# A change to a kernel

A Trainium2 kernel in raw Bass. Each change is traced through the code before it is run; then its result is given, and at the end why.

## The inputs

From the reference program:

~~~python
D_MODEL = 1024
BATCH = 1
SEQ = 1024
DEPTH = 1
D_MIX = D_MODEL
POOL_WIDTH = D_MIX // 4
POOL_WINDOWS = (2, 4, 8, 16)
N_POOL_GROUPS = len(POOL_WINDOWS)
POOL_GROUP_DIM = POOL_WIDTH // N_POOL_GROUPS
SSD_WIDTH = D_MIX - POOL_WIDTH
SSD_HEAD_DIM = 64
SSD_HEADS = SSD_WIDTH // SSD_HEAD_DIM
SSD_GROUPS = 4
SSD_HEADS_PER_GROUP = SSD_HEADS // SSD_GROUPS
SSD_STATE = 128
SSD_CONV = 4
SSD_CHUNK = 128
SSD_CONV_DIM = SSD_WIDTH + 2 * SSD_GROUPS * SSD_STATE
IN_PROJ_DIM = POOL_WIDTH + SSD_WIDTH + SSD_CONV_DIM + SSD_HEADS
N_EXPERT_GROUPS = 4
EXPERTS_PER_GROUP = 8
N_EXPERTS = N_EXPERT_GROUPS * EXPERTS_PER_GROUP
TOP_K = 2
EXPERT_FF = 512
MOE_BLOCK = 128
NORM_EPS = 1e-6
N_MIXERS = 4
HEAD_DIM = 64
N_Q_HEADS = D_MODEL // HEAD_DIM
N_KV_HEADS = 4
GQA_GROUP = N_Q_HEADS // N_KV_HEADS
ATTN_Q_DIM = N_Q_HEADS * HEAD_DIM
ATTN_KV_DIM = N_KV_HEADS * HEAD_DIM
ATTN_IN_DIM = ATTN_Q_DIM + 2 * ATTN_KV_DIM
SWA_WINDOW = 128
SWA_BLOCK = 128
MOBA_BLOCK = 256
def setup_inputs(seed=0):
    out = dict(first_inputs(seed))
    for name, value in second_inputs(seed + 1).items():
        if name != "x":
            out[name + "_2"] = value
    return out
def setup_inputs(seed=0):
    import zlib
    import numpy as np
    out = dict(_drawn_inputs(seed))
    spreads = {}
    factors = {'b_group': 6.06,
     'b_router': 4.984,
     'norm_mix_2': 5.799,
     'norm_ffn_2': 4.076,
     'swa_sinks_2': 31.464}
    for name, (base, spread) in spreads.items():
        noise = np.random.default_rng([zlib.crc32(name.encode()), seed]).standard_normal(out[name].shape)
        drawn = base * np.exp(spread * noise) if base else spread * noise
        out[name] = __import__('jax').numpy.asarray(drawn.astype(out[name].dtype))
    for name, factor in factors.items():
        out[name] = (out[name] * factor).astype(out[name].dtype)
    return out
~~~

## The kernel

This version passes the check below. Parts that the changes do not touch are left out, as marked.

~~~python
from contextlib import ExitStack, contextmanager
import concourse.bass as bass
from concourse import mybir
import numpy as np
ALU = mybir.AluOpType
ACT = mybir.ActivationFunctionType
AX = mybir.AxisListType
F32 = mybir.dt.float32
F32R = mybir.dt.float32r
I32 = mybir.dt.int32
P = 128
T = 1024
D = 1024
KT = D // P
NT = T // P
HALF = 512
POOL_T, SSD_T, CONV_T = 2, 6, 14
CONV = 4
HEADS, HD, GROUPS, STATE = 12, 64, 4, 128
# ... lines 20 to 22 left out
EG, EPG = 4, 8
NE = EG * EPG
FF = 512
TOK = 32
CT = P // TOK
NGRP = -(-(2 * T // TOK + NE - 1) // CT)
# ... lines 29 to 35 left out
EPS = 1e-6
# ... lines 37 to 49 left out
CONSTS = {}
# ... lines 51 to 56 left out
class Lane:
    def __init__(self, stage, key):
        self.stage, self.key = stage, key
        self.sem = stage.sem("n_" + key)
        self.count, self.i, self.per, self.base, self.loops = CREDIT, None, 0, 0, 0
    def start(self, eng):
        self.e = eng
        eng.sem_inc(self.sem, CREDIT)
        return eng
    def at(self):
        return self.count if self.i is None else self.i * self.per + self.count
    def __call__(self, ins, name=None):
        ins.then_inc(self.sem, 1)
# ... lines 70 to 73 left out
    def settle(self):
        self.e.wait_ge(self.sem, self.at())
# ... lines 76 to 80 left out
        self.per = self.stage.counts.get(key, 1)
# ... lines 82 to 86 left out
        self.stage.marks[key] = self.count - start
        self.count = start + trips * self.per
        self.per = 0
class Stage:
# ... lines 91 to 101 left out
    def sb(self, name, shape, dt=F32):
        return self.ctx.enter_context(self.nc.sbuf_tensor(f"{self.name}_{name}", shape, dt))
    def ps(self, name, shape, dt=F32):
        return self.ctx.enter_context(self.nc.psum_tensor(f"{self.name}_{name}", shape, dt))
    def sem(self, name):
        self.sems.append(self.ctx.enter_context(self.nc.semaphore(f"{self.name}_{name}")))
        return self.sems[-1]
    def block(self):
        return self.nc.Block()
    def wait(self, eng, lane, name, i=None):
        count, per, trips = self.counts.get((self.name, lane.key, name), (CREDIT + 1, 0, 0))
        if trips and i is None:
            i = trips - 1
        eng.wait_ge(lane.sem, count + per * i if trips and per else count)
class Steps:
    def __init__(self, st, lead, owner):
        self.lead, self.owner = lead, owner
        self.sem = {n: st.sem("s_" + n) for names in owner.values() for n in names}
    def start(self, e, eng):
        for n in self.owner[eng]:
            e.sem_inc(self.sem[n], self.lead)
    def done(self, ins, name):
        ins.then_inc(self.sem[name], 1)
    def skip(self, e, name):
        e.sem_inc(self.sem[name], 1)
    def wait(self, e, name, step):
        e.wait_ge(self.sem[name], step + (self.lead + 1))
class Gemm:
    def __init__(self, st, kt=KT, psum=True):
        self.st = st
        self.raw = st.sb("w_raw", [P, 2, kt * P])
        self.hi = st.sb("w_hi", [P, 2, kt * P], F32R)
        self.lo = st.sb("w_lo", [P, 2, kt * P], F32R)
        if psum:
            self.banks()
        self.s_loaded = [st.sem(f"w_loaded{b}") for b in range(2)]
        self.s_first, self.s_hi, self.s_split, self.s_mult, self.s_emptied = (
            st.sem(n) for n in ("w_first_hi", "w_hi", "w_split", "w_mult", "w_emptied"))
    def banks(self):
        self.acc = [self.st.ps(f"acc{b}", [P, T]) for b in range(2)]
    def load(self, sp, i, base, b, src, kt=KT):
        sp.wait_ge(self.s_split, 2 * i + (base + b + 1))
        sp.dma_start(self.raw[:, b, 0:kt * P], src).then_inc(self.s_loaded[b], 16)
    def split(self, pool, i, base, b, kt=KT):
        raw, hi, lo = (x[:, b, 0:kt * P] for x in (self.raw, self.hi, self.lo))
        pool.wait_ge(self.s_loaded[b], 16 * i + 16 * (base // 2 + 1))
        pool.wait_ge(self.s_mult, 2 * i + (base + b + 1))
        pool.nop(nofuse=True)
        pool.tensor_copy(hi, raw).then_inc(self.s_hi, 1)
        pool.wait_ge(self.s_hi, 2 * i + (base + b + 1))
        pool.tensor_tensor(lo, raw, hi.bitcast(F32), ALU.subtract).then_inc(self.s_split, 1)
    def first(self, sp=None, by=None, srcs=()):
        for b in range(2):
            if sp:
                sp.dma_start(self.raw[:, b, :], srcs[b]).then_inc(self.s_loaded[b], 16)
            if by:
                if b == 0:
                    by.sem_inc(self.s_split, 2)
                by.wait_ge(self.s_loaded[b], 16)
                by.nop(nofuse=True)
                by.tensor_copy(self.hi[:, b, :], self.raw[:, b, :]).then_inc(self.s_first, 1)
                by.wait_ge(self.s_first, b + 1)
                by.tensor_tensor(self.lo[:, b, :], self.raw[:, b, :], self.hi[:, b, :].bitcast(F32), ALU.subtract).then_inc(self.s_split, 1)
    def after_first(self, pool):
        pool.wait_ge(self.s_split, 4)
        pool.sem_inc(self.s_hi, 2)
    def mult(self, pe, i, base, b, xh, xl, kt=KT, hs=(0, HALF), before=None, to=None):
        pe.wait_ge(self.s_split, 2 * i + (base + b + 3))
        pe.wait_ge(self.s_emptied, 2 * i + (base + b + 1))
        for h in hs:
            o = self.acc[b][:, h:h + HALF] if to is None else self.acc[b][:, to:to + HALF]
            for k in range(kt):
                if before and h == hs[0]:
                    before(k)
                for t, (w, x) in enumerate(((self.hi, xh), (self.hi, xl), (self.lo, xh))):
                    m = pe.matmul(o, w[:, b, k * P:(k + 1) * P], x[:, k, h:h + HALF],
                                  start=(k == 0 and t == 0), stop=(k == kt - 1 and t == 2))
        m.then_inc(self.s_mult, 1)
    def ready(self, eng, i, base, b):
        eng.wait_ge(self.s_mult, 2 * i + (base + b + 3))
    def empty(self, ins):
        return ins.then_inc(self.s_emptied, 1)
    def emptied(self, eng, i, base, b):
        eng.wait_ge(self.s_emptied, 2 * i + (base + b + 3))
def tile_of(x, i, b=0, step=2):
    return x[:, bass.ds(step * i + b, 1), :].rearrange("p a t -> p (a t)")
class Kernel:
    def __init__(self, nc, ins, out, counts, marks):
        self.nc, self.ins, self.out, self.counts, self.marks = nc, ins, out, counts, marks
    def clear_sems(self, e):
        for s in self.done_sems:
            e.sem_clear(s)
    def stage(self, name):
        return Stage(self.nc, name, self.counts, self.marks)
    def build(self, upto=None):
        nc = self.nc
        with ExitStack() as ctx:
# ... lines 199 to 201 left out
            self.mod = sb("mod", [P, 48])
            self.x = sb("x_res", [P, KT, T])
            self.acc_sq = sb("acc_sq", [P, T])
            self.tables(sb)
            self.xt_dram = nc.dram_tensor("xt_scratch", (P, KT, T), F32).ap()
            self.h_dram = nc.dram_tensor("h_scratch", (T, D), F32).ap()
            self.y_dram = nc.dram_tensor("y_scratch", (NGRP * P, D), F32).ap()
            with nc.sbuf_tensor("xh_mix", [P, KT, T], F32R) as self.xh, nc.sbuf_tensor("xl_mix", [P, KT, T], F32R) as self.xl:
# ... lines 210 to 216 stand in the diff
                self.raw = self.weights.sb("raw", [P, RING, 2 * D])
                self.xg, self.idx = self.weights.sb("xg", [P, D]), self.weights.sb("idx", [P, 1], I32)
                self.s_w = [self.weights.sem(f"w{p}") for p in range(UT // 2)]
                self.s_idx, self.s_g = self.weights.sem("idx"), self.weights.sem("gathered")
                self.route()
                self.experts()
            self.xh = sb("xh", [P, KT, T], F32R)
            self.xl = sb("xl", [P, KT, T], F32R)
# ... lines 225 to 227 left out
    def col(self, name, k=0, n=1):
        a = COLS[name].start + k
        return self.cols[:, a:a + n]
    def const(self, name, rows=P):
        at = CONSTS[name]
        if at.start >= NEARLY:
            return self.late[0:rows, at.start - NEARLY:at.stop - NEARLY]
        return self.consts[0:rows, at]
    def rstd(self, st, sq_sum, total, rstd, name="rstd", after=None):
        def pe(e):
            after(e)
            for h in range(0, T, HALF):
                m = e.matmul(total[:, h:h + HALF], self.const("ones"), sq_sum[:, h:h + HALF], start=True, stop=True)
            st.pe(m, name + "_sum")
        def dve(e):
            st.wait(e, st.pe, name + "_sum")
            st.dve(e.tensor_scalar(rstd[:, :], total[:, :], 1.0 / D, EPS, ALU.mult, ALU.add))
            st.dve.settle()
            st.dve(e.reciprocal(rstd[:, :], rstd[:, :]), name + "_inv")
        def act(e):
            st.wait(e, st.dve, name + "_inv")
            st.act(e.activation(rstd[:, :], rstd[:, :], ACT.Sqrt), name)
        return pe, dve, act
    def scale_split(self, st, rstd, scale, shift, tmp, rstd_name):
        lanes = {0: st.dve, 1: st.dve if shift is not None else st.pool}
        def lo(e, k):
            st.wait(e, st.act, f"hi{k}")
            hi, out, t = self.xh[:, k, :].bitcast(F32), self.xl[:, k, :], tmp[:, k % 4, :]
            if shift is None:
                ins = e.tensor_tensor(out, t, hi, ALU.subtract)
            else:
                ins = e.scalar_tensor_tensor(out, t, shift[:, k:k + 1], hi, ALU.add, ALU.subtract)
            lanes[k % 2](ins, f"lo{k}")
        def dve(e):
            for k in range(KT + 1):
                if k < KT:
                    if k >= 4:
                        st.wait(e, lanes[k % 2], f"lo{k - 4}")
                    elif k == 0:
                        st.wait(e, st.act, rstd_name)
                    st.dve(e.scalar_tensor_tensor(tmp[:, k % 4, :], self.x[:, k, :], scale[:, k:k + 1], rstd[:, :],
                                                  ALU.mult, ALU.mult), f"scaled{k}")
                if k >= 1 and lanes[(k - 1) % 2] is st.dve:
                    lo(e, k - 1)
        def act(e):
            if shift is not None:
                st.wait(e, st.dve, "mod")
            for k in range(KT):
                st.wait(e, st.dve, f"scaled{k}")
                if shift is None:
                    st.act(e.activation(self.xh[:, k, :], tmp[:, k % 4, :], ACT.Copy), f"hi{k}")
                else:
                    st.act(e.activation(self.xh[:, k, :], tmp[:, k % 4, :], ACT.Identity, bias=shift[:, k:k + 1]), f"hi{k}")
        def pool(e):
            for k in range(1, KT, 2) if shift is None else ():
                lo(e, k)
        return dve, act, pool
    def sum_squares(self, st, sq, acc, ready, each=lambda e, k: None):
        def act(e):
            ready(e)
            for k in range(KT):
                if k >= 2:
                    st.wait(e, st.dve, f"sq_added{k - 2}")
                each(e, k)
                st.act(e.activation(sq[:, k % 2, :], self.x[:, k, :], ACT.Square), f"sq{k}")
        def dve(e, ks=range(KT)):
            for k in ks:
                st.wait(e, st.act, f"sq{k}")
                if k == 0:
                    st.dve(e.tensor_copy(acc[:, :], sq[:, 0, :]), "sq_added0")
                else:
                    st.dve.settle()
                    st.dve(e.tensor_tensor(acc[:, :], acc[:, :], sq[:, k % 2, :], ALU.add), f"sq_added{k}")
        return act, dve
    def modulation(self, st, wa, silu_c, s_wa, first, trips, per=3):
        s_ada = st.sem("ada")
# ... lines 304 to 307 left out
        def dve(e, i):
            for k in range(per):
                e.wait_ge(s_wa[k], 16 * i + 16)
                e.scalar_tensor_tensor(wa[k], wa[k], 1.0, silu_c[:, :], ALU.mult, ALU.mult,
                                       accum_out=self.mod[:, bass.ds(per * i + (first + k), 1)]).then_inc(s_ada, 1)
# ... lines 313 to 319 left out
            st.dve(e.tensor_scalar(self.mod[:, one], self.mod[:, one], 1.0, None, ALU.add), "mod")
        return load, dve, finish, s_ada
    def prepare(self):
        ins = self.ins
        with self.stage("prep") as st:
            xtok = st.sb("xtok", [P, 4, D])
            wa, silu_c = st.sb("wa", [P, 6, D]), st.sb("silu_c", [P, D])
            sq, acc, rstd, tmp = st.sb("sq", [P, 2, D]), st.sb("acc", [P, T]), st.sb("rstd", [P, T]), st.sb("tmp", [P, 4, T])
            turned = [st.ps(f"turned{b}", [P, D]) for b in range(2)]
            total = st.ps("total", [P, T])
            s_cols, s_c, s_out = st.sem("cols"), st.sem("c"), st.sem("xt_out")
            s_x, s_wa = [st.sem(f"x{b}") for b in range(4)], [st.sem(f"wa{b}") for b in range(6)]
            rstd_pe, rstd_dve, rstd_act = self.rstd(st, acc, total, rstd, after=lambda e: st.wait(e, st.dve, "sum3"))
            sc_dve, sc_act, sc_pool = self.scale_split(st, rstd, self.mod[:, 8:16], self.mod[:, 0:8], tmp, "rstd")
            ada_load, ada_dve, ada_finish, s_ada = self.modulation(st, [wa[:, k, :] for k in range(6)], silu_c, s_wa, 0, MOD_FIRST // 2, per=6)
            with st.block() as blk:
                @blk.sync
                def _(e):
                    e.dma_start(self.cols[:, :], ins["cols"]).then_inc(s_cols, 16)
                    e.dma_start(self.consts[:, :], ins["consts"][:, 0:NEARLY]).then_inc(s_cols, 16)
                    with e.Fori(0, NT // 4) as i:
                        for b in range(4):
                            st.wait(e, st.pe, f"turn{b}", i - 1)
                            e.dma_start(xtok[:, b, :], ins["x"][4 * i + b]).then_inc(s_x[b], 16)
# ... lines 344 to 350 left out
                def _(e):
                    st.pe.start(e)
                    e.wait_ge(s_cols, 32)
                    with st.pe.loop(NT // 4) as i:
                        for b in range(4):
                            e.wait_ge(s_x[b], 16 * i + 16)
                            st.wait(e, st.act, f"xt{(b - 2) % 4}", i if b >= 2 else i - 1)
                            for k in range(KT):
                                m = e.transpose(turned[b % 2][:, k * P:(k + 1) * P], xtok[:, b, k * P:(k + 1) * P], self.const("ident"))
                            st.pe(m, f"turn{b}")
                    rstd_pe(e)
# ... lines 362 to 378 left out
                def _(e):
# ... lines 380 to 382 left out
                    with st.dve.loop(NT // 4) as i:
                        for b in range(4):
                            st.wait(e, st.act, f"sq{b}", i)
# ... lines 386 to 395 left out
                def _(e):
                    st.pool.start(e)
                    sc_pool(e)
            self.done_sems = st.sems
    def mixer_in(self):
        ins, nc = self.ins, self.nc
        self.keep = ExitStack()
        sb = lambda n, s: self.keep.enter_context(nc.sbuf_tensor(n, s, F32))
        self.xbc = sb("xbc", [P, CONV_T, T])
        self.zs = self.x[:, 0:SSD_T, :]
# ... lines 406 to 409 left out
        with self.stage("in") as st:
# ... lines 411 to 429 left out
            with st.block() as blk:
                @blk.sync
                def _(e):
                    g.first(sp=e, srcs=[W[b] for b in range(2)])
                    e.dma_start(c_rows, ins["c_rows"]).then_inc(s_c, 16)
                    self.clear_sems(e)
                    with e.Fori(0, N_SILU + N_Z - 1) as i:
                        for b in range(2):
                            g.load(e, i, 2, b, W[2 * i + (2 + b)])
                        ada_load(e, i)
                    ada_load(e, N_SILU + N_Z - 1)
                    e.dma_start(wpool[:, :, :], ins["w_pool"]).then_inc(s_wp, 16)
                    for j, (b, base) in enumerate(TAIL):
                        g.load(e, 0, base, b, W[BD + j])
                @blk.gpsimd
                def _(e):
                    st.pool.start(e)
                    g.after_first(e)
                    with e.Fori(0, N_SILU + N_Z - 1) as i:
                        for b in range(2):
                            g.split(e, i, 2, b)
                    for b, base in TAIL:
                        g.split(e, 0, base, b)
# ... lines 453 to 487 left out
                def _(e):
# ... lines 489 to 528 left out
                    for j in range(POOL_T):
                        for h in range(2):
                            st.wait(e, st.pe, f"pool{j}{h}")
                            st.act(e.activation(self.xh[:, j, h * HALF:(h + 1) * HALF], mix[h][:, :], ACT.Copy,
                                                scale=self.col("pool_scale", j)), f"pool_hi{j}{h}")
                @blk.vector
                def _(e):
# ... lines 536 to 583 left out
                    for j in range(POOL_T):
# ... lines 585 to 597 left out
                        for half, src in ((0, s), (1, r)):
                            rows = slice(64 * half, 64 * half + 64)
                            first = self.consts[rows, CONSTS["pool_first"].start + 16 * j:CONSTS["pool_first"].start + 16 * j + 16]
                            inv = self.consts[rows, CONSTS["pool_inv"].start + j:CONSTS["pool_inv"].start + j + 1]
# ... lines 602 to 612 left out
    def ssd(self):
        ins, xbc = self.ins, self.xbc
        with self.stage("ssd") as st:
# ... lines 616 to 630 left out
            s_sel, s_fill, s_zeros, s_state0 = (st.sem(n) for n in ("sel", "fill", "zeros", "state0"))
# ... lines 632 to 639 left out
            steps = Steps(st, 4, {"pe": ("x_turned", "b_turned", "cb", "bc", "y", "states"),
# ... lines 641 to 643 left out
            done, wait = steps.done, steps.wait
# ... lines 645 to 650 left out
            with st.block() as blk:
                @blk.sync
                def _(e):
                    e.dma_start(sel[:, :], ins["sel"]).then_inc(s_sel, 16)
                    self.clear_sems(e)
                    e.wait_ge(s_zeros, 1)
                    with e.Fori(2 * T // P, NGRP) as i:
                        e.dma_start(self.y_dram[bass.ds(i * P, P), :].rearrange("p (a d) -> p a d", a=2), zeros.unsqueeze(1).to_broadcast([P, 2, HALF])).then_inc(s_fill, 16)
                    e.wait_ge(s_fill, 16 * (NGRP - 2 * T // P))
# ... lines 660 to 771 left out
                def _(e):
# ... lines 773 to 787 left out
                    def decay_cb(c, b):
                        wait(e, "exp_seg", c)
                        wait(e, "cbm", c)
                        done(e.tensor_tensor(groups(m[b], CH), groups(m[b], CH),
                                             heads(cbm, CH).unsqueeze(2).to_broadcast([P, GROUPS, HPG, CH]), ALU.mult), "m")
# ... lines 793 to 807 left out
                        if more:
                            x_dt(c + 1)
                    e.memset(state[:, :], 0.0).then_inc(s_state0, 1)
                    e.memset(zeros, 0.0).then_inc(s_zeros, 1)
                    e.wait_ge(s_state0, 1)
                    x_dt(0)
                    arguments(0, 0)
# ... lines 815 to 906 stand in the diff
                            g.split(e, i, 2, b)
                @blk.tensor
# ... lines 909 to 923 stand in the diff
                        else:
                            route(k - 1)
                    st.pe(route(KT - 1), "logits")
# ... lines 927 to 933 stand in the diff
                            st.wait(e, st.dve, f"added{k - 2}")
                        st.act(e.activation(sq[:, k % 2, :], x[:, k, :], ACT.Square), f"sq{k}")
                        e.dma_start(self.xt_dram[:, k, :], x[:, k, :]).then_inc(self.s_spill, 16)
                @blk.vector
# ... lines 938 to 950 stand in the diff
                        g.empty(e.scalar_tensor_tensor(x[:, k, :], g.acc[k % 2][:, :], self.mod[:, 16 + k:17 + k], x[:, k, :], ALU.mult, ALU.add))
                        st.wait(e, st.act, f"sq{k}")
                        st.dve.settle()
                        st.dve(e.tensor_tensor(acc[:, :], acc[:, :], sq[:, k % 2, :], ALU.add), f"added{k}")
                        if k == 0:
                            st.wait(e, st.pe, "shifted")
# ... lines 957 to 962 stand in the diff
        self.expert_of = sb("expert_of", [P, NTAB], I32)
        self.end_of = sb("end_of", [P, NE], I32)
        self.groups = sb("groups", [P, 1], I32)
        self.rows = sb("rows", [P, NGRP + 2], I32)
        self.w_route, self.b_route = sb("w_route", [P, KT, EG + NE]), sb("b_route", [P, EG + NE])
        self.lg = self.w_route[:, :, :].rearrange("p k r -> p (k r)")
    def route(self):
        ins, nc, x = self.ins, self.nc, self.x
        R, NB = EG + NE, NGRP + 2
        with self.stage("route") as st:
            htok = st.sb("htok", [P, 2, D])
            root = st.sb("root", [P, NT])
            self.late, s_late = st.sb("late", [P, NCONST - NEARLY]), st.sem("late")
            one_p = st.sb("one_p", [P, 2 * NT, P])
            turned = [st.ps(f"turned{b}", [P, D]) for b in range(2)]
            ranks, small = st.ps("ranks", [P, HALF]), st.ps("small", [P, HALF])
            s_h = [st.sem(f"h{b}") for b in range(2)]
            W = {}
            def buf(name, *shape):
                n = int(np.prod(shape))
# ... lines 983 to 994 left out
            with st.block() as blk:
                @blk.sync
                def _(e):
                    e.dma_start(self.late[:, :], ins["consts"][:, NEARLY:NCONST]).then_inc(s_late, 16)
                    for n in range(2 * NPAIR):
                        o, p = n // NPAIR, n % NPAIR
                        if o:
                            e.wait_ge(self.s_w[p], 16 * o)
                        e.dma_start(self.raw[:, n, :].rearrange("p (a d) -> p a d", a=2), self.expert_pair(o, p)).then_inc(self.s_w[p], 16)
                    e.wait_ge(self.s_spill, 16 * KT)
# ... lines 1005 to 1033 left out
                def _(e):
# ... lines 1035 to 1038 left out
                    st.wait(e, st.dve, "inv")
# ... lines 1040 to 1052 left out
                def _(e):
                    st.wait(e, st.dve, "rows")
                    e.tensor_copy(self.idx[:, :], self.rows[:, 0:1]).then_inc(self.s_idx, 1)
                    e.wait_ge(self.s_idx, 1)
                    for b in range(2):
                        e.wait_ge(s_h[b], 16 * (NT // 2) + 16)
                    e.nop(nofuse=True)
                    e.indirect_dma_start(out=self.xg[:, :], out_offset=None, in_=self.h_dram,
                                         in_offset=bass.IndirectOffsetOnAxis(ap=self.idx[:, 0:1], axis=0)).then_inc(self.s_g, 16)
                @blk.vector
                def _(e):
# ... lines 1064 to 1071 left out
                    def first_largest(v, n, onehot, most):
                        eq, low = buf(f"eq{n}", NT, n), buf("low", NT)
# ... lines 1074 to 1150 left out
                    do(e.tensor_copy(self.rows[:, :], small[:, NT:NT + NB]), "rows")
# ... lines 1152 to 1161 left out
        src, at = (self.ins["w13"], 2 * P * p) if p < KT // 2 else (self.ins["w2"], 2 * P * (p - KT // 2))
        return src[x, at:at + 2 * P, :].rearrange("(a p) d -> p a d", p=P)
    def experts(self):
# ... lines 1165 to 1169 left out
        with self.stage("moe") as st:
# ... lines 1171 to 1189 left out
            rows = lambda j: slice(TOK * j, TOK * (j + 1))
# ... lines 1191 to 1208 left out
            def copy_x(e, k, g):
                e.wait_ge(s_xturn, g + 1)
                scale, shift = self.mod[:, 32:40], self.mod[:, 24:32]
# ... lines 1212 to 1219 left out
            with st.block() as blk:
# ... lines 1221 to 1268 left out
                def _(e):
# ... lines 1270 to 1303 left out
                    def group(g, unit, first=False):
# ... lines 1305 to 1321 left out
                def _(e):
# ... lines 1323 to 1335 left out
                    def group(g, unit, first=False):
# ... lines 1337 to 1372 left out
                def _(e):
                    n = ngroups(e)
                    e.sem_inc(s_yout, 2)
                    def gated(v, u):
# ... lines 1377 to 1382 left out
                    def group(g, unit, first=False):
# ... lines 1384 to 1410 left out
    def middle(self):
        x, ins = self.x, self.ins
        self.keep = ExitStack()
# ... lines 1414 to 1416 left out
        with self.stage("mid") as st:
# ... lines 1418 to 1420 left out
            sq = st.sb("sq", [P, 2, KT * P])
            rows = [self.acc_sq[:, :].rearrange("p (r t) -> p r t", r=2), st.sb("rows1", [P, 2, HALF])]
# ... lines 1423 to 1426 left out
            sums, spread = st.ps("sums", [P, HALF]), st.ps("spread", [P, HALF])
# ... lines 1428 to 1432 left out
            with st.block() as blk:
                @blk.sync
                def _(e):
                    g.first(sp=e, srcs=[W[b] for b in range(2)])
                    with e.Fori(0, QKV // 2 - 1) as i:
                        for b in range(2):
                            g.load(e, i, 2, b, W[2 * i + (2 + b)])
                    with e.Fori(0, QKV // 2) as i:
                        for b in range(2):
                            g.load(e, i, QKV, b, W[2 * i + b])
# ... lines 1443 to 1522 left out
                def _(e):
                    st.act.start(e)
                    e.preload_act_table(ACT.Sqrt)
                    def scale(n):
# ... lines 1527 to 1569 left out
                def _(e):
# ... lines 1571 to 1573 left out
                    fw, gate = self.col("final_norm_w", 0, KT), self.mod[:, 40:48]
# ... lines 1575 to 1586 left out
                    def low(h, ks):
                        for k in ks:
                            st.wait(e, st.act, f"hi{h}{k}")
                            st.dve(e.scalar_tensor_tensor(self.xl[:, k, half(h)], x[:, k, half(h)], fold[:, k:k + 1],
                                                          self.xh[:, k, half(h)].bitcast(F32), ALU.mult, ALU.subtract), f"lo{h}{k}")
# ... lines 1592 to 1659 left out
    def attention(self):
        qkv, QT, G4 = self.qkv, Q_HEADS * HD // P, Q_HEADS // KV_HEADS
        K0, V0 = QT, QT + 2
        LEAD = 2 * KV_HEADS
        with self.stage("att") as st:
# ... lines 1665 to 1682 left out
            steps = Steps(st, LEAD, owner)
# ... lines 1684 to 1703 left out
                def _(e):
                    e.dma_start(dist[:, :, :], self.ins["dist"]).then_inc(s_dist, 16)
# ... lines 1706 to 1833 left out
                        done(e.tensor_tensor(esink[:, j, :], neg[:, j, :], nsink[:, j, :], ALU.subtract), "shift")
# ... lines 1835 to 1863 left out
    def tail(self):
        x, acc_sq, ins = self.x, self.acc_sq, self.ins
        ah, al = self.xh, self.xl
        HT, LASTW = NT // 2, FF_PARTS[-1]
        with self.stage("ff") as st:
            g = Gemm(st)
            yh, yl = st.sb("yh", [P, KT, T], F32R), st.sb("yl", [P, KT, T], F32R)
            rstd, a, gs = (st.sb(n, [P, T]) for n in ("rstd", "a", "gs"))
            sq = gs
            rt = st.sb("rt", [P, NT])
            total = st.ps("total", [P, T])
# ... lines 1875 to 1878 left out
            parts, base, wide = [], KT, 0
# ... lines 1880 to 1886 left out
            halves = [(h, j) for h in range(2) for j in range(KT)]
            span = lambda h: slice(HALF * h, HALF * (h + 1))
            with st.block() as blk:
# ... lines 1890 to 1911 left out
                def _(e):
                    g.after_first(e)
                    with e.Fori(0, KT // 2 - 1) as i:
                        for b in range(2):
                            g.split(e, i, 2, b)
                    for n, w, at, b_up, b_down in parts:
                        with e.Fori(0, w) as i:
                            for b in range(2):
                                g.split(e, i, b_up, b)
                        with e.Fori(0, KT if n == len(parts) - 1 else KT // 2) as i:
                            for b in range(2):
                                g.split(e, i, b_down, b, kt=w)
                @blk.tensor
                def _(e):
                    st.pe.start(e)
                    e.sem_inc(g.s_mult, 2)
# ... lines 1928 to 1971 left out
                def _(e):
# ... lines 1973 to 1998 left out
                    def root(h):
                        st.wait(e, st.dve, f"inv{h}")
# ... lines 2001 to 2020 left out
                def _(e):
                    st.dve.start(e)
                    e.sem_inc(g.s_emptied, 2)
                    g.first(by=e)
                    st.dve(e.memset(acc_sq[:, :], 0.0))
                    with st.dve.loop(KT // 2) as i:
                        for b in range(2):
# ... lines 2028 to 2034 left out
                            st.wait(e, st.act, f"sq{b}", i)
# ... lines 2036 to 2038 left out
                    st.wait(e, st.act, "rstd")
                    for n, w, at, b_up, b_down in parts:
                        with st.dve.loop(w) as i:
# ... lines 2042 to 2050 left out
                            st.wait(e, st.act, f"hi{n}", i)
# ... lines 2052 to 2067 left out
                    for h, j in halves:
# ... lines 2069 to 2071 left out
                        st.wait(e, st.act, f"sq{h}{j}")
# ... lines 2073 to 2077 left out
def tiles(w, kt=None):
    K, N = w.shape
    return np.ascontiguousarray(w.reshape(K // P, P, N // P, P).transpose(2, 1, 0, 3)).reshape(N // P, P, K)
def layout(a):
# ... lines 2082 to 2085 left out
    u, z, xbc, dt = np.split(first, [256, 1024, 2816], axis=1)
# ... lines 2087 to 2097 left out
    cols[:, COLS["d_skip"]] = per_tile(np.repeat(a["d_skip"][0], HD))
    cols[:, COLS["pool_scale"]] = per_tile(a["pool_scale"][0])
    cols[:, COLS["ssd_norm_w"]] = per_tile(a["ssd_norm_w"][0])
# ... lines 2101 to 2104 left out
    cols[:, COLS["router_b"]] = np.concatenate([a["b_group"][0], a["b_router"][0]])[None]
# ... lines 2106 to 2108 left out
    k = np.arange(P)
    consts = np.zeros((P, NCONST), f)
    consts[:, CONSTS["ident"]] = np.eye(P)
    consts[:, CONSTS["ones"]] = 1
    consts[:, CONSTS["upto"]] = k[:, None] <= k[None]
    consts[:, CONSTS["before"]] = k[:, None] < k[None]
    window = np.array([[2, 4], [8, 16]])[:, k // 64].T
    consts[:, CONSTS["pool_first"]] = (window[:, :, None] / np.minimum(np.arange(1, 17), window[:, :, None])).reshape(P, 32)
    consts[:, CONSTS["pool_inv"]] = 1.0 / window
    consts[:, CONSTS["iota8"]] = np.arange(8)
    consts[:, CONSTS["iota128"]] = np.arange(P)
    consts[:, CONSTS["group_steps"]] = np.arange(NGRP) * CT
    consts[:, CONSTS["tokid"]] = k[:, None] + P * np.arange(NT)
# ... lines 2122 to 2128 stand in the diff
    for g in range(4):
        wpool[64 * (g % 2):64 * (g % 2) + 64, g // 2, 64 * (g % 2):64 * (g % 2) + 64] = a["w_pool"][0, g]
    down = a["ffn_w_down_2"][0]
# ... lines 2132 to 2138 stand in the diff
        "c_rows": np.tile(a["c"][0].reshape(1, D), (P, 1)),
        "w_in": tiles(np.concatenate([xbc, z, dt, pad, u], axis=1)),
        "w_pool": wpool,
        "w_out": tiles(a["w_out"][0]),
        "w_route": np.ascontiguousarray(np.concatenate([a["w_group"][0], a["w_router"][0]], 1).reshape(KT, P, EG + NE).transpose(1, 0, 2)),
        "w13": np.ascontiguousarray(a["w13"][0]), "w2": np.ascontiguousarray(a["w2"][0]),
        "w_qkv": tiles(wqkv),
# ... lines 2146 to 2149 left out
def program(nc, shapes, counts):
    ins = {k: nc.dram_tensor(f"in_{k}", s, F32, kind="ExternalInput").ap() for k, s in shapes.items()}
# ... lines 2152 to 2155 left out
def kernel(**inputs):
    import concourse.bacc as bacc
    from concourse.bass_utils import run_bass_kernel_spmd
    arrays = layout({k: np.asarray(v) for k, v in inputs.items()})
    shapes = {k: v.shape for k, v in arrays.items()}
    counts = {}
    for _ in range(3):
# ... lines 2163 to 2166 left out
~~~

## The check

Each version is built for the chip and then run in the instruction-level simulator with its race detector on. The run must end, and the outputs must be finite and agree with the reference within bounds. A version can fail by a data race, a semaphore race, a deadlock, NaN or inf, wrong values, a read of memory that it has not written, or a refusal by the build. The simulator fills memory that was never written with NaN and refuses most reads of bytes that still belong to an earlier tile.

## Change 1, to the kernel above

~~~diff
--- before.py
+++ after.py
@@ -210,7 +210,6 @@
                 self.prepare()
                 self.mixer_in()
                 self.ssd()
-                self.gate_norm()
                 self.s_spill = ctx.enter_context(nc.semaphore("x_spilled"))
                 self.mixer_out()
             with self.stage("moew") as self.weights:
@@ -815,92 +814,43 @@
                     decay_cb(0, 0)
                     chunks(e, body)
             self.done_sems = st.sems
-    def gate_norm(self):
-        xbc, zs = self.xbc, self.zs
-        with self.stage("gate") as st:
-            member = st.sb("member", [P, SSD_T, GROUPS])
-            member_t = st.sb("member_t", [GROUPS, SSD_T, P])
-            rstd, tmp = st.sb("rstd", [GROUPS, T]), st.sb("tmp", [P, 2, T])
-            group_sum = st.ps("group_sum", [GROUPS, T])
-            total = [st.ps(f"total{b}", [P, T]) for b in range(2)]
-            s_member = st.sem("member")
-            with st.block() as blk:
-                @blk.sync
-                def _(e):
-                    self.clear_sems(e)
-                    e.dma_start(member[:, :, :], self.ins["member"]).then_inc(s_member, 16)
-                    e.dma_start(member_t[:, :, :], self.ins["member_t"]).then_inc(s_member, 16)
-                @blk.tensor
-                def _(e):
-                    st.pe.start(e)
-                    e.wait_ge(s_member, 32)
-                    for j in range(SSD_T):
-                        st.wait(e, st.act, f"sq{j}")
-                        for h in range(0, T, HALF):
-                            k = e.matmul(group_sum[:, h:h + HALF], member[:, j, :], zs[:, j, h:h + HALF], start=(j == 0), stop=(j == SSD_T - 1))
-                    st.pe(k, "group_sum")
-                    st.wait(e, st.act, "rstd")
-                    for j in range(SSD_T):
-                        if j >= 2:
-                            st.wait(e, st.dve, f"normed{j - 2}")
-                        for h in range(0, T, HALF):
-                            k = e.matmul(total[j % 2][:, h:h + HALF], member_t[:, j, :], rstd[:, h:h + HALF], start=True, stop=True)
-                        st.pe(k, f"spread{j}")
-                @blk.scalar
-                def _(e):
-                    st.act.start(e)
-                    for j in range(SSD_T):
-                        st.wait(e, st.dve, f"gated{j}")
-                        st.act(e.activation(zs[:, j, :], xbc[:, SSD_T + j, :], ACT.Square), f"sq{j}")
-                    st.wait(e, st.dve, "inv")
-                    st.act(e.activation(rstd[:, :], rstd[:, :], ACT.Sqrt), "rstd")
-                    for j in range(SSD_T):
-                        st.wait(e, st.dve, f"normed{j}")
-                        st.act(e.activation(self.xh[:, POOL_T + j, :], tmp[:, j % 2, :], ACT.Copy), f"hi{j}")
-                @blk.gpsimd
-                def _(e):
-                    st.pool.start(e)
-                    for j in range(SSD_T):
-                        st.wait(e, st.act, f"hi{j}")
-                        st.pool(e.tensor_tensor(self.xl[:, POOL_T + j, :], tmp[:, j % 2, :],
-                                                self.xh[:, POOL_T + j, :].bitcast(F32), ALU.subtract), f"lo{j}")
-                @blk.vector
-                def _(e):
-                    st.dve.start(e)
-                    for j in range(SSD_T):
-                        y = xbc[:, SSD_T + j, :]
-                        st.dve(e.scalar_tensor_tensor(y, xbc[:, j, :], self.col("d_skip", j), y, ALU.mult, ALU.add))
-                        st.dve.settle()
-                        st.dve(e.tensor_tensor(y, y, zs[:, j, :], ALU.mult), f"gated{j}")
-                    st.wait(e, st.pe, "group_sum")
-                    st.dve(e.tensor_scalar(rstd[:, :], group_sum[:, :], GROUPS / (SSD_T * P), EPS, ALU.mult, ALU.add))
-                    st.dve.settle()
-                    st.dve(e.reciprocal(rstd[:, :], rstd[:, :]), "inv")
-                    for j in range(SSD_T):
-                        st.wait(e, st.pe, f"spread{j}")
-                        if j >= 2:
-                            st.wait(e, st.pool, f"lo{j - 2}")
-                        st.dve(e.scalar_tensor_tensor(tmp[:, j % 2, :], xbc[:, SSD_T + j, :], self.col("ssd_norm_w", j),
-                                                      total[j % 2][:, :], ALU.mult, ALU.mult), f"normed{j}")
-        self.keep.close()
     def mixer_out(self):
         x, acc, ins = self.x, self.acc_sq, self.ins
+        xbc, zs, Q = self.xbc, self.zs, T // 4
         R = EG + NE
         with self.stage("mixout") as st:
             g = Gemm(st)
-            sq, wide, wr = st.sb("sq", [P, 2, T]), st.sb("wide", [P, KT, P]), st.sb("wr", [P, KT, R])
+            wide, wr = st.sb("wide", [P, KT, P]), st.sb("wr", [P, KT, R])
+            sq = xbc[:, 0:2, :]
+            member, member_t = st.sb("member", [P, SSD_T, 32]), st.sb("member_t", [P, SSD_T, P])
+            rstd = st.sb("rstd", [P, Q])
             logits, shifted = st.ps("logits", [P, HALF]), st.ps("shifted", [P, HALF])
-            s_x, s_wr = st.sem("x"), st.sem("wr")
+            group_sum = logits[:, 0:Q]
+            total = [st.ps(f"total{b}", [P, HALF]) for b in range(2)]
+            s_x, s_wr, s_member = st.sem("x"), st.sem("wr"), st.sem("member")
+            halves = [slice(h * HALF, (h + 1) * HALF) for h in range(2)]
+            steps = [(h, j) for h in range(2) for j in range(SSD_T)]
+            y = lambda h, j: xbc[:, SSD_T + j, halves[h]]
             with st.block() as blk:
                 @blk.sync
                 def _(e):
+                    e.dma_start(member[:, :, :], ins["member"]).then_inc(s_member, 16)
+                    e.dma_start(member_t[:, :, :], ins["member_t"]).then_inc(s_member, 16)
                     g.first(sp=e, srcs=[ins["w_out"][b] for b in range(2)])
                     e.dma_start(wr[:, :, :], ins["w_route"]).then_inc(s_wr, 16)
+                    self.clear_sems(e)
                     with e.Fori(0, KT // 2 - 1) as i:
                         for b in range(2):
                             g.load(e, i, 2, b, ins["w_out"][2 * i + (2 + b)])
                 @blk.gpsimd
                 def _(e):
+                    st.pool.start(e)
+                    st.pool(e.memset(acc[:, :], 0.0))
+                    e.wait_ge(s_wr, 16)
+                    scale, shift = self.mod[:, 32:40], self.mod[:, 24:32]
+                    st.pool(e.tensor_tensor(self.w_route[:, :, :], wr[:, :, :], scale.unsqueeze(2).to_broadcast([P, KT, R]), ALU.mult))
+                    for k in range(KT):
+                        st.pool(e.tensor_scalar(wide[:, k, :], self.const("ones"), shift[:, k:k + 1], None, ALU.mult), "wide")
                     g.after_first(e)
                     with e.Fori(0, KT // 2 - 1) as i:
                         for b in range(2):
@@ -909,15 +859,45 @@
                 def _(e):
                     st.pe.start(e)
                     e.sem_inc(g.s_mult, 2)
+                    e.wait_ge(s_member, 32)
+                    for j in range(SSD_T):
+                        st.wait(e, st.act, f"gate_sq{j}")
+                        for q in range(4):
+                            m = e.matmul(group_sum[32 * q:32 * q + 32, :], member[:, j, :], zs[:, j, q * Q:(q + 1) * Q],
+                                         start=(j == 0), stop=(j == SSD_T - 1), tile_position=(0, 32 * q))
+                    st.pe(m, "group_sum")
+                    st.wait(e, st.act, "rstd")
+                    for n, (h, j) in enumerate(steps):
+                        if n >= 2:
+                            st.wait(e, st.dve, "normed%d%d" % steps[n - 2])
+                        for q in range(2):
+                            rows = slice(64 * h + 32 * q, 64 * h + 32 * q + 32)
+                            m = e.matmul(total[n % 2][:, q * Q:(q + 1) * Q], member_t[rows, j, :], rstd[rows, :],
+                                         start=True, stop=True, tile_position=(64 * h + 32 * q, 0))
+                        st.pe(m, f"spread{h}{j}")
+                    def first_product():
+                        e.wait_ge(g.s_split, 3)
+                        e.wait_ge(g.s_emptied, 1)
+                        for h in range(2):
+                            for k in range(KT):
+                                if k >= POOL_T:
+                                    st.wait(e, st.dve, f"lo{h}{k - POOL_T}")
+                                for t, (w, xs) in enumerate(((g.hi, self.xh), (g.hi, self.xl), (g.lo, self.xh))):
+                                    m = e.matmul(g.acc[0][:, halves[h]], w[:, 0, k * P:(k + 1) * P], xs[:, k, halves[h]],
+                                                 start=(k == 0 and t == 0), stop=(k == KT - 1 and t == 2))
+                        m.then_inc(g.s_mult, 1)
                     def route(k):
                         g.emptied(e, k // 2, 0, k % 2)
                         for t in range(NT):
                             m = e.matmul(logits[:, t * R:(t + 1) * R], x[:, k, t * P:(t + 1) * P], self.w_route[:, k, :], start=(k == 0 and t == 0), stop=(k == KT - 1 and t == NT - 1))
                         return m
                     for k in range(KT):
-                        g.mult(e, k // 2, 0, k % 2, self.xh, self.xl)
+                        if k:
+                            g.mult(e, k // 2, 0, k % 2, self.xh, self.xl)
+                        else:
+                            first_product()
                         if k == 0:
-                            st.wait(e, st.dve, "wide")
+                            st.wait(e, st.pool, "wide")
                             for j in range(KT):
                                 m = e.matmul(shifted[:, 0:R], wide[:, j, :], wr[:, j, :], start=(j == 0), stop=(j == KT - 1))
                             st.pe(m, "shifted")
@@ -927,7 +907,16 @@
                 @blk.scalar
                 def _(e):
                     st.act.start(e)
+                    for j in range(SSD_T):
+                        st.wait(e, st.dve, f"gated{j}")
+                        st.act(e.activation(zs[:, j, :], xbc[:, SSD_T + j, :], ACT.Square), f"gate_sq{j}")
+                    e.preload_act_table(ACT.Sqrt)
+                    st.wait(e, st.dve, "inv")
+                    st.act(e.activation(rstd[:, :], rstd[:, :], ACT.Sqrt), "rstd")
                     e.dma_start(x[:, :, :], self.xt_dram).then_inc(s_x, 16)
+                    for h, j in steps:
+                        st.wait(e, st.dve, f"normed{h}{j}")
+                        st.act(e.activation(self.xh[:, POOL_T + j, halves[h]], y(h, j), ACT.Copy), f"hi{h}{j}")
                     for k in range(KT):
                         g.emptied(e, k // 2, 0, k % 2)
                         if k >= 2:
@@ -938,13 +927,24 @@
                 def _(e):
                     st.dve.start(e)
                     e.sem_inc(g.s_emptied, 2)
+                    for j in range(SSD_T):
+                        st.dve(e.scalar_tensor_tensor(xbc[:, SSD_T + j, :], xbc[:, j, :], self.col("d_skip", j), xbc[:, SSD_T + j, :], ALU.mult, ALU.add))
+                        st.dve.settle()
+                        st.dve(e.tensor_tensor(xbc[:, SSD_T + j, :], xbc[:, SSD_T + j, :], zs[:, j, :], ALU.mult), f"gated{j}")
+                    st.wait(e, st.pe, "group_sum")
+                    st.dve(e.tensor_scalar(rstd[:, :], group_sum, GROUPS / (SSD_T * P), EPS, ALU.mult, ALU.add))
+                    st.dve.settle()
+                    st.dve(e.reciprocal(rstd[:, :], rstd[:, :]), "inv")
                     g.first(by=e)
-                    st.dve(e.memset(acc[:, :], 0.0))
-                    e.wait_ge(s_wr, 16)
-                    scale, shift = self.mod[:, 32:40], self.mod[:, 24:32]
-                    st.dve(e.tensor_tensor(self.w_route[:, :, :], wr[:, :, :], scale.unsqueeze(2).to_broadcast([P, KT, R]), ALU.mult))
-                    for k in range(KT):
-                        st.dve(e.tensor_scalar(wide[:, k, :], self.const("ones"), shift[:, k:k + 1], None, ALU.mult), "wide")
+                    def low(h, j):
+                        st.wait(e, st.act, f"hi{h}{j}")
+                        st.dve(e.tensor_tensor(self.xl[:, POOL_T + j, halves[h]], y(h, j), self.xh[:, POOL_T + j, halves[h]].bitcast(F32), ALU.subtract), f"lo{h}{j}")
+                    for n, (h, j) in enumerate(steps):
+                        st.wait(e, st.pe, f"spread{h}{j}")
+                        st.dve(e.scalar_tensor_tensor(y(h, j), y(h, j), self.col("ssd_norm_w", j), total[n % 2][:, :], ALU.mult, ALU.mult), f"normed{h}{j}")
+                        if n:
+                            low(*steps[n - 1])
+                    low(*steps[-1])
                     e.wait_ge(s_x, 16)
                     for k in range(KT):
                         g.ready(e, k // 2, 0, k % 2)
@@ -957,6 +957,7 @@
                             st.dve(e.tensor_tensor(self.b_route[:, :], shifted[:, 0:R], self.cols[:, COLS["router_b"]], ALU.add))
                     st.wait(e, st.pe, "logits")
                     st.dve(e.tensor_copy(self.lg, logits[:, 0:NT * R]))
+        self.keep.close()
     def tables(self, sb):
         self.slots = sb("slots", [P, 2 * NT], I32)
         self.gates = sb("gates", [P, 2 * NT])
@@ -2122,7 +2123,7 @@
     sel = np.zeros((HEADS, HEADS, P), f)
     sel[np.arange(HEADS), np.arange(HEADS)] = 1
     group = np.arange(SSD_T * P).reshape(SSD_T, P) // (SSD_T * P // GROUPS)
-    member = (group.T[:, :, None] == np.arange(GROUPS)).astype(f)
+    member = (group.T[:, :, None] == np.arange(32)).astype(f)
     d = P + k[:, None] - np.arange(2 * P)[None]
     ok = (d >= 0) & (d < P)
     wpool = np.zeros((P, POOL_T, P), f)
@@ -2132,7 +2133,7 @@
     at = np.cumsum((0,) + FF_PARTS) * P
     return {
         "cols": cols, "consts": consts, "sel": sel.reshape(HEADS, -1), "member": member,
-        "member_t": np.ascontiguousarray(member.transpose(2, 1, 0)),
+        "member_t": np.tile(np.ascontiguousarray(member.transpose(2, 1, 0)), (4, 1, 1)),
         "dist": np.stack([np.where(ok, -d, 0), np.where(ok, 0, -BIG)], 1).astype(f),
         "x": np.ascontiguousarray(a["x"][0]).reshape(NT, P, D),
         "w_ada": np.ascontiguousarray(a["w_ada"][0].T).reshape(-1, P, D),
~~~

### Trace

1. Hunks in order.
- `build`: the call to `gate_norm` goes.
- `gate_norm`: removed, and its work moves into `mixer_out`. Its `clear_sems` and `keep.close()` move too.
- `mixout` buffers: `sq` becomes a view of `xbc[:, 0:2, :]`. `member` is [128,6,32], `member_t` [128,6,128], `rstd` [128,256]. `group_sum` is `logits[:, 0:256]`, and two `total` banks are new.
- sync: two more DMAs, plus the clear.
- gpsimd: takes the `acc` memset, `w_route` and `wide` from the vector engine.
- tensor: tiled group sums, tiled spreads, `first_product`.
- scalar: `gate_sq`, `rstd`, `hi`.
- vector: gating, `normed`, `low`.
- `keep.close()` moves to the end of `mixer_out`. `layout` widens `member` to 32 columns and tiles `member_t` four times.

2. PSUM space. `acc0` and `acc1` are [128,1024] fp32, two banks each, so four. `logits`, `shifted`, `total0` and `total1` take one each. The sum is eight of eight banks, which fits.

3. SBUF growth. `xbc` is 14*4096 = 57344 bytes and now lives beside a 24 KiB `Gemm`. With `x`, `xh` and `xl` at 32 KiB each, the named large buffers come to about 180 KiB, and the small ones add roughly ten. The other `keep` tensors (lines 406 to 409) are left out, so no exact total can be formed. The visible sum is under about 208 KiB.

4. Layout values. `group.T[:, :, None] == np.arange(32)` gives [128,6,32], with columns 4 to 31 zero. The transpose is [32,6,128], and tiling by four gives [128,6,128], matching the tile. For the unused rows of `rstd`, the sum is 0, plus 1e-6, reciprocal 1e6, root 1000. This is finite, and it is multiplied by zero rows of `member_t`. All 128 partitions of `group_sum` are written, because four q tiles of 32 cover them. No NaN arises.

5. Group sum. For j=0, q=0..3 writes partitions 0-31, 32-63, 64-95 and 96-127 of one bank. Do four open accumulation groups clear each other? The Trainium skill's PSUM page says a `first_mm` clears bank × quadrant, and each q owns its own quadrant. Different column tiles may share a bank on disjoint partitions. The suspicion falls.

6. `zs` aliases `x[:, 0:6]`, and the scalar queue loads `x` over it. Who still reads `zs`? The vector reads end at `gated5`, and the tensor reads end at `group_sum`. The vector engine's `inv` follows `st.wait(e, st.pe, "group_sum")`, and the scalar engine waits for `inv` before the DMA. The `gate_sq` writes were waited on by the tensor engine. `st.wait(e, st.dve, "inv")` closes it.

7. `sq` aliases `xbc[:, 0:2]`. The last readers are the d_skip operations at j=0,1, which precede `gated1` in the vector lane. The scalar engine waits on `gated5` long before `sq0`, so this is ordered.

8. Spreads, n=0: h=0, j=0. q=0 uses `member_t[0:32]` at tile row 0 and writes `total[0][:, 0:256]`. q=1 uses rows 32:64 at tile row 32 and writes `total[0][:, 256:512]`. `total[0]` is [128,512] fp32, exactly one bank, and M=128 covers every quadrant. Does anything stand between the two matmuls? No: the wait on `normed` comes before the q loop, and `st.pe` follows only the last matmul. The middle trip n=6 (h=1, j=0) does the same at rows 64 and 96, and n=11 again in `total[1]`. The Trainium skill's PSUM page says different row tiles cannot access the same bank at once and that software must keep them apart; it measured PSUM_COLLISION for such writes at four or more columns. Its TensorE page says matmuls in distinct row groups run concurrently. So this pair is a bank conflict by the chip's rules. Whether the simulator models it is not shown.

9. `normed` and `low`. `normed00` writes `y(0,0)` in place, the scalar engine waits on it and writes `xh`, and `low` waits on `hi00`. `total[n % 2]` is rewritten at n only after `normed` of n-2. On the last trip, `low(*steps[-1])` runs after the loop. Each wait has its producer, and none forms a cycle: for n=1 the vector engine waits on `spread01`, which needs no `normed`.

10. `first_product`. `g.s_split` gets 2, then 3 when the first lo part ends, so the wait for 3 is met. `s_emptied` starts at 2, so its wait for 1 is met. For k=2 and up, `lo{h}{k-2}` is waited on. The increment takes `s_mult` from 2 to 3.

11. Work moved to gpsimd: who orders `st.pool(e.memset(acc[:, :], 0.0))` before its reader? The first reader is the vector line `e.tensor_tensor(acc[:, :], acc[:, :], sq[:, k % 2, :], ALU.add)` at k=0. Its preceding waits are `s_x`, `g.ready(0)`, scalar `sq0`, and `st.dve.settle()`.
- `s_x` comes from a DMA on the scalar queue.
- `g.ready` needs `s_mult` >= 3, met by `first_product`, whose waits are on `s_split` (raised by the vector engine), `s_emptied` (the same) and `lo` (the same).
- `sq0` waits on `s_emptied` >= 3, from the vector engine.
- `settle` covers only the vector engine's own lane, and the memset has left that lane.

12. Does another gpsimd edge reach k=0? The tensor engine waits on `st.pool` "wide" only after `first_product()` has raised `s_mult`. The vector engine learns of it through `st.wait(e, st.pe, "shifted")`, printed after the k=0 addition, under `if k == 0:`. The gpsimd `split` comes after `after_first`, and products from it are needed only at k=2. So the memset and the first addition of `acc` have no ordering path. In time the memset will usually be long finished, so the values would be right, but a race detector that follows semaphores sees an unordered write against a read and write on two engines.

13. `w_route` and `wide` on gpsimd: route(0) comes after the `wide` wait, whose lane count includes the earlier `w_route` product. That part is ordered. `wide` operands are SBUF only, so they are legal for gpsimd.

14. `clear_sems` now runs in `mixout`. Whether freed numbers are reused depends on lines 91 to 101, which are left out.

15. Weighing. The `acc` memset against the k=0 addition is unordered on every schedule, and the row-tile pair sharing a `total` bank is a second conflict, met earlier in time. Both belong to one class. Space, deadlock and values close on the printed lines. The forecast is a data race.

Verdict before the run: it fails with a data race (chance of passing: 7 in 100).

### Result

The version failed with a data race.

~~~text
PsumBankConflict: PSUM bank conflict (core 0): PE WRITE(mixout_total0) and the earlier PE WRITE(mixout_total0) both use PSUM bank 6, partitions 0-31, and nothing orders them: the earlier instruction is PE instruction #1656 and engine PE is only synchronized with PE instructions through #1655. PSUM collision: two Tensor Engine matmuls from different row tiles (stationary operands at SBUF partitions 0 and 32, tiling mode 32x128) write the same PSUM bank quadrant (partitions 0-127 and 0-127) without ordering. The PE array runs different row tiles of one tiling mode concurrently; on trn2 this is NRT error 1004 (PSUM_COLLISION) at 4 or more fp32 columns per matmul and silently wrong sums at 1-2 columns.
Prior Instruction I-2332 :  PE Matmult wait:S[mixout_n_act]>=407 out=[dt.float32@mixout_total0_set:[[512, 128], [1, 256]]] in=[dt.float32@mixout_rstd_set:[[256, 32], [1, 256]], dt.float32@mixout_member_t_set:[[768, 32], [1, 128]]] start_tensor_calc=True stop_tensor_calc=True tile_size=(32, 128) tile_position=(0, 0) 
Current Instruction I-2333 :  PE Matmult out=[dt.float32@mixout_total0_set+256:[[512, 128], [1, 256]]] in=[dt.float32@mixout_rstd_set+8192:[[256, 32], [1, 256]], dt.float32@mixout_member_t_set+24576:[[768, 32], [1, 128]]] start_tensor_calc=True stop_tensor_calc=True tile_size=(32, 128) tile_position=(32, 0)  update:S[mixout_n_pe]++1
~~~

## Trying a fix

Step 8 found the reported fault: I-2332 at `tile_position=(0, 0)` and I-2333 at `(32, 0)` both write `mixout_total0`, bank 6, without a wait. Step 12 found the unordered `acc` memset, which would show next. All eight banks are taken, so a wait between the two matmuls fits best.

~~~diff
--- before.py
+++ after.py
@@ -846,5 +846,5 @@
                 def _(e):
                     st.pool.start(e)
-                    st.pool(e.memset(acc[:, :], 0.0))
+                    st.pool(e.memset(acc[:, :], 0.0), "zeroed")
                     e.wait_ge(s_wr, 16)
                     scale, shift = self.mod[:, 32:40], self.mod[:, 24:32]
@@ -875,4 +875,7 @@
                             m = e.matmul(total[n % 2][:, q * Q:(q + 1) * Q], member_t[rows, j, :], rstd[rows, :],
                                          start=True, stop=True, tile_position=(64 * h + 32 * q, 0))
+                            if q == 0:
+                                st.pe(m)
+                                st.pe.settle()
                         st.pe(m, f"spread{h}{j}")
                     def first_product():
@@ -946,4 +949,5 @@
                             low(*steps[n - 1])
                     low(*steps[-1])
+                    st.wait(e, st.pool, "zeroed")
                     e.wait_ge(s_x, 16)
                     for k in range(KT):
~~~

Each pair of spreads now has the first matmul's own increment and a tensor-engine wait before the second, for all 12 steps. The vector engine waits for the memset before it adds to `acc`. Named waits move with the lane counts, and neither wait needs a later instruction, so no cycle arises. The main risk left is the moved `clear_sems` against the semaphore `x_spilled`, whose number rests on left-out lines. Chance of passing: 78 in 100.

The patched version passed the check.

The patched version passed, though it was not run on a chip. It cures both missing orders; no run tested the memset wait alone, so "would show next" is not proven. The patch gives up the overlap of the two row tiles in each spread step. "All eight banks are taken" holds for allocation, yet `g.acc[1]` is idle until k=1 and could hold the second tile. The forecast's doubt about `x_spilled` guessed at left-out lines.

## Why change 1 failed

The deciding rule is on the Trainium skill's PSUM page: TensorE writes from different row tiles of one tiling mode may not use one bank × quadrant at once, and software must order them. Before the change, both spread matmuls of a step used one row tile, and the `acc` memset ran in the vector engine's own lane, ahead of `settle`. The memset's rule: its reader on another engine must be ordered after it, as the patched version does here by a wait on its lane. A chip would be harmed by the spreads: the page measured error 1004 at four or more columns, and each matmul has 256.

The trace in hindsight. The forecast of a data race was right. Step 8 decided it. Its open doubt, whether the simulator models the conflict, is settled: it does.

Step 15 called the row-tile pair "met earlier in time", and the message bears that out.

The second fault, of steps 11 and 12, was not reported, since the run stopped earlier. On the printed lines it stands, and the patched version removes it with `st.wait(e, st.pool, "zeroed")` before the k loop on the vector engine.

Steps 3 and 14 touch left-out lines: the SBUF total and the semaphore clearing. The build got past space, and the patched version passed with the moved `clear_sems` in place.

To carry over. When a small-K matmul is split into row tiles by its operands' start partitions, check that different row tiles of one tiling mode issued without a wait or an explicit drain between them do not write the same PSUM bank and quadrant, since disjoint columns there still collide. When a memset moves to another engine, check that its first reader is ordered after it, by a wait on that engine's lane or through other engines' waits.
